# A change to a kernel

A Trainium2 kernel in raw Bass. Each change is traced through the code before it is run; then its result is given, and at the end why.

## The inputs

From the reference program:

~~~python
D_MODEL = 1024
BATCH = 1
SEQ = 1024
DEPTH = 1
DEC_BATCH = 8
DEC_SEQ = 1
PAST_LEN = 8192
PAGE_SIZE = 128
HEAD_DIM = 64
D_MIX = D_MODEL
N_Q_HEADS = 8
N_KV_HEADS = 2
Q_PER_KV = N_Q_HEADS // N_KV_HEADS
D_ATTN = N_Q_HEADS * HEAD_DIM
D_KV = N_KV_HEADS * HEAD_DIM
D_CONV = D_MIX - D_ATTN
WINDOW = 128
ATT_BLOCK = 128
CONV_WIDTH = 31
CONV_STATE = CONV_WIDTH - 1
D_IN = D_ATTN + 2 * D_KV + 2 * D_CONV
N_KEYS = 128
N_EXPERTS = N_KEYS * N_KEYS
PEER_HEADS = 8
PEER_TOPK = 16
D_KEY = 256
D_HALF = D_KEY // 2
PEER_CHUNK = 256
D_PLE = 256
EPS = 1e-6
NEG = -1e30
kernel_name = 'hymba_conformer_swa_peer_step'
_drawn_inputs = setup_inputs
def setup_inputs(seed: int = 0) -> dict:
    key = jax.random.key(seed)
    ks = jax.random.split(key, 26)
    nrm = lambda k, shape, s: s * jax.random.normal(k, shape, jnp.float32)
    L = DEPTH
    return {
        'x_prompt': nrm(ks[0], (BATCH, SEQ, D_MODEL), 1.0),
        'x_sample': nrm(ks[1], (DEC_BATCH, DEC_SEQ, D_MODEL), 1.0),
        'cache_k': nrm(ks[2], (L, DEC_BATCH, WINDOW, N_KV_HEADS, HEAD_DIM), 1.0),
        'cache_v': nrm(ks[3], (L, DEC_BATCH, WINDOW, N_KV_HEADS, HEAD_DIM), 1.0),
        'state_conv': nrm(ks[4], (L, DEC_BATCH, CONV_STATE, D_CONV), 0.5),
        'p_prompt': nrm(ks[5], (L, BATCH, SEQ, D_PLE), 1.0),
        'p_sample': nrm(ks[6], (L, DEC_BATCH, DEC_SEQ, D_PLE), 1.0),
        'norm_mix': 1.0 + nrm(ks[7], (L, D_MODEL), 0.01),
        'w_in': nrm(ks[8], (L, D_MODEL, D_IN), D_MODEL ** -0.5),
        'q_gain': 1.0 + nrm(ks[9], (L, HEAD_DIM), 0.01),
        'k_gain': 1.0 + nrm(ks[10], (L, HEAD_DIM), 0.01),
        'attn_sinks': nrm(ks[11], (L, N_Q_HEADS), 0.5),
        'conv_dw_w': nrm(ks[12], (L, CONV_WIDTH, D_CONV), CONV_WIDTH ** -0.5),
        'conv_dw_b': nrm(ks[13], (L, D_CONV), 0.01),
        'conv_ln_g': 1.0 + nrm(ks[14], (L, D_CONV), 0.01),
        'conv_ln_b': nrm(ks[15], (L, D_CONV), 0.01),
        'w_out': nrm(ks[16], (L, D_MIX, D_MODEL), D_MIX ** -0.5),
        'norm_ffn': 1.0 + nrm(ks[17], (L, D_MODEL), 0.01),
        'peer_wq': nrm(ks[18], (L, D_MODEL, PEER_HEADS * D_KEY), D_MODEL ** -0.5),
        'peer_sub_keys': nrm(ks[19], (L, 2, N_KEYS, D_HALF), D_HALF ** -0.5),
        'peer_u': nrm(ks[20], (L, N_EXPERTS, D_MODEL), D_MODEL ** -0.5),
        'peer_v': nrm(ks[21], (L, N_EXPERTS, D_MODEL), PEER_HEADS ** -0.5),
        'norm_ple': 1.0 + nrm(ks[22], (L, D_MODEL), 0.01),
        'w_ple_proj': nrm(ks[23], (L, D_PLE, D_MODEL), D_PLE ** -0.5),
        'w_ple_gate': nrm(ks[24], (L, D_MODEL, D_MODEL), D_MODEL ** -0.5),
    }
def setup_inputs(seed=0):
    import zlib
    import numpy as np
    out = dict(_drawn_inputs(seed))
    spreads = {}
    factors = {'norm_mix': 4.67,
     'q_gain': 8.0,
     'k_gain': 5.15,
     'conv_dw_b': 3.571,
     'conv_ln_g': 21.601,
     'conv_ln_b': 18.775,
     'norm_ffn': 12.784,
     'norm_ple': 200.0,
     'attn_sinks': 33.562}
    for name, (base, spread) in spreads.items():
        noise = np.random.default_rng([zlib.crc32(name.encode()), seed]).standard_normal(out[name].shape)
        drawn = base * np.exp(spread * noise) if base else spread * noise
        out[name] = __import__('jax').numpy.asarray(drawn.astype(out[name].dtype))
    for name, factor in factors.items():
        out[name] = (out[name] * factor).astype(out[name].dtype)
    return out
~~~

## The kernel

This version passes the check below. Parts that the changes do not touch are left out, as marked.

~~~python
import concourse.bass as bass
from concourse import mybir
from contextlib import ExitStack
F32 = mybir.dt.float32
U32 = mybir.dt.uint32
ALU = mybir.AluOpType
ACT = mybir.ActivationFunctionType
AX = mybir.AxisListType
P = 128
D = 1024
KD = D // P
SEQ = 1024
NT = SEQ // P
NB = 8
# ... lines 15 to 17 left out
CONV = D - QW
CT = CONV // P
TAPS = 31
HIST = TAPS - 1
# ... lines 22 to 28 left out
ARENA = 52900
BANK = 512
PH = 8
TOPK = 16
NKEY = 128
CHOICES = PH * TOPK
# ... lines 35 to 38 left out
MOST_LISTS = 4
DIAGS = 4
# ... lines 41 to 49 stand in the diff
    query0=(None, None, None, 4, 14), query1=(None, None, None, 4, 14), query2=(None, None, None, 6, 16), query3=(None, None, None, 6, 16),
# ... lines 51 to 60 stand in the diff
    return p if q == 0 else len(START) + (q - 1) * len(STEADY) + p
def part_of_row(t, k):
    return max(p for p, (head, _) in enumerate(parts_of(t)) if head * TOPK <= k)
def parts_at(t, j, stage):
    if t == 0:
        for p, at in enumerate(START_AT[stage]):
# ... lines 67 to 74 stand in the diff
    return k % 5 == 0 or k == CHOICES - 1
def v_turn(k):
    return sum(by_vector(i) == by_vector(k) for i in range(k))
PE_ROWS = sum(not by_vector(k) for k in range(CHOICES))
DVE_ROWS = CHOICES - PE_ROWS
# ... lines 80 to 88 left out
TURN, S_TURN = count_turns()
class Chain:
    def __init__(self, eng, sem, base=0):
        self.eng, self.sem, self.base, self.n = eng, sem, base, 0
    def link(self, ins):
        self.n += 1
        ins.then_inc(self.sem, 1)
        self.eng.wait_ge(self.sem, self.base + self.n)
def carve(arena, start):
    at = [start]
# ... lines 99 to 109 left out
    take.at = at
# ... lines 111 to 113 left out
def hymba_step(nc, x_prompt, x_sample, cache_k, cache_v, state_conv, p_prompt, p_sample, norm_mix, w_in,
# ... lines 115 to 118 left out
    with ExitStack() as ctx:
        def sb(name, shape, dt=F32):
            return ctx.enter_context(nc.sbuf_tensor(name, shape, dt))
        ident = sb("ident", [P, P])
        eps = sb("eps", [P, 1])
        norm_cols = sb("norm_cols", [P, 2, KD])
        arena = sb("arena", [P, ARENA])
# ... lines 126 to 128 left out
        ahead.at[0] = AHEAD
        ranking = dict(
            wq_main=wq_main,
            wq_last=ahead(2 * PH * P),
            hq=ahead(D),
# ... lines 134 to 138 left out
        for name in ("wq_in", "rank_rows_in", "xq_landed", "xq_rms", "hn_ready", "hnT_ready", "hT_copied", "keysT_ready",
                     "keysT_copied", "act_rank_step", "dve_rank_step"):
            ranking[name] = ctx.enter_context(nc.semaphore(name))
        x1 = nc.dram_tensor("x1", (NT + 1, P, D), F32, kind="Internal").ap()
# ... lines 143 to 148 left out
def mixer(nc, ident, eps, norm_cols, arena, x1, x_prompt, x_sample, cache_k, cache_v, state_conv, norm_mix, w_in,
# ... lines 150 to 154 left out
    with ExitStack() as ctx:
        def sem(name):
            return ctx.enter_context(nc.semaphore(name))
        ZB = ctx.enter_context(nc.psum_tensor("ZB", [P, 4 * BANK], F32))
        TB = ctx.enter_context(nc.psum_tensor("TB", [P, 4 * BANK], F32))
# ... lines 160 to 173 left out
        gluT = take(CT, HIST + P)
# ... lines 175 to 179 left out
        acc = take(CT, P)
# ... lines 181 to 183 left out
        chan = take(CT, TAPS + 3)
        norm_rows = take(P)
# ... lines 186 to 195 left out
        take.at[0] = s_take.at[0]
# ... lines 197 to 201 left out
        hist = hT.rearrange("p a b -> p (a b)")[:, 0:CT * NB * TAPS].rearrange("p (c b j) -> p c b j", c=CT, b=NB)
        prod = squares[:, 0:CT * NB * TAPS].rearrange("p (c b j) -> p c b j", c=CT, b=NB)
        assert take.at[0] <= ARENA, take.at[0]
# ... lines 205 to 207 left out
        top, ntop, esink = stat[:, 33:41], stat[:, 41:49], stat[:, 49:57]
        more = take(64)
# ... lines 210 to 215 stand in the diff
        window_cleared = sem("window_cleared")
        x_landed, res_landed, x1_stored = sem("x_landed"), sem("x_res_landed"), sem("x1_stored")
# ... lines 218 to 223 left out
        conv_done, c_ready, cvar_ready, crms_ready = sem("conv_done"), sem("conv_tok_ready"), sem("conv_var_ready"), sem("conv_rms_ready")
# ... lines 225 to 228 left out
        act_step, dve_step, act_on, dve_on, pool_on = sem("act_step"), sem("dve_step"), sem("act_on"), sem("dve_on"), sem("pool_on")
# ... lines 230 to 241 left out
        def _(sp):
            def load_x(t):
                sp.wait_ge(xn_ready, t)
                sp.dma_start(x_in, x_prompt[0, bass.ds(t * P, P), :]).then_inc(x_landed, 16)
# ... lines 246 to 365 left out
        def _(act):
# ... lines 367 to 383 left out
            def conv_affine(t, R):
                act.wait_ge(lnT_ready, t + 1)
                for c in range(CT):
                    scale, shift = chan[:, c, TAPS + 1:TAPS + 2], chan[:, c, TAPS + 2:TAPS + 3]
                    src = TB[:, 2 * BANK + c * P:2 * BANK + c * P + R]
# ... lines 389 to 445 left out
            nc.scalar.activation(keysT[:, :, P], TB[:, QW:QW + NB], ACT.Copy).then_inc(kT_new, 1)
            act.wait_ge(kT_ready, 1)
            nc.scalar.activation(keysT[:, :, 0:P], ZB[:, 0:NB * P].rearrange("p (b k) -> p b k", k=P), ACT.Copy).then_inc(kT_copied, 1)
# ... lines 449 to 459 left out
            nc.scalar.activation(new_T[0:NB, 0:rows], TB[0:NB, 2 * BANK:2 * BANK + rows], ACT.Copy).then_inc(pT_copied, 1)
# ... lines 461 to 470 left out
            Chain(act, ranking["act_rank_step"]).link(nc.scalar.activation(
                ranking["hT"].rearrange("p a b -> p (a b)"), xq, ACT.Square, accum_out=small[:, 0:1]))
            nc.scalar.activation(small[:, 1:2], small[:, 0:1], ACT.Sqrt, bias=eps[:, :], scale=1.0 / D).then_inc(ranking["xq_rms"], 1)
            act.wait_ge(ranking["hnT_ready"], 1)
            nc.scalar.activation(ranking["hT"], TB[:, 0:D].rearrange("p (k t) -> p k t", t=P), ACT.Copy).then_inc(ranking["hT_copied"], 1)
# ... lines 476 to 483 stand in the diff
            def x_norm(t, R, steps):
                dve.wait_ge(squared, t + 1)
                steps.link(nc.vector.reciprocal(rstd[0:R, :], rms[0:R, :]))
                nc.vector.tensor_scalar(xn[0:R, :], x_in[0:R, :], rstd[0:R, :], None, ALU.mult).then_inc(xn_ready, 1)
            def x_gain(t, R):
                dve.wait_ge(xT_ready, t + 1)
                TT(hT[:, :, 0:R], ZB[:, 0:D].rearrange("p (k t) -> p k t", k=KD)[:, :, 0:R],
                   norm_cols[:, 0, :].unsqueeze(2).to_broadcast([P, KD, R]), ALU.mult).then_inc(hT_ready, 1)
            def qk_sums(t, R):
                dve.wait_ge(qk_squared, t + 1)
                nc.vector.tensor_reduce(ss10[0:R, :], squares[0:R, 0:QW + KW].rearrange("p (h d) -> p h d", d=HD), AX.X,
                                        ALU.add).then_inc(qk_summed, 1)
            def heads_and_glu(t, R, steps):
# ... lines 497 to 509 left out
                TT(k_out, k_out, kg[0:R, :].unsqueeze(1).to_broadcast([R, KV, HD]), ALU.mult).then_inc(qk_ready, 1)
                dve.wait_ge(sig_ready, t + 1)
                TT(glu[0:R, :], ZB[0:R, ZA:ZA + CONV], gate[0:R, :], ALU.mult).then_inc(glu_ready, 1)
# ... lines 513 to 516 left out
            def conv_norm(t, R, steps):
# ... lines 518 to 523 left out
                nc.vector.tensor_scalar(xn[0:R, 0:CONV], TB[0:R, BANK:2 * BANK], mv[0:R, 0:1], rstd_c[0:R, :], ALU.subtract,
                                        ALU.mult).then_inc(ln_ready, 1)
            def silu(t, R):
                dve.wait_ge(cy_ready, t + 1)
                TT(mixedT[:, GROUP:KD, 0:R], conv_y[:, :, 0:R], conv_s[:, :, 0:R], ALU.mult).then_inc(mix_ready, 1)
            def residual(t, R, bank=2):
# ... lines 530 to 548 stand in the diff
                dve.wait_ge(bias_set, t + 1)
                flat = probs.rearrange("p h k -> p (h k)")
                steps.link(nc.vector.scalar_tensor_tensor(out=flat, in0=TB[:, :], scalar=HD ** -0.5,
                                                          in1=bias.rearrange("p h k -> p (h k)"), op0=ALU.mult, op1=ALU.add))
                steps.link(nc.vector.tensor_reduce(top[:, :], probs[:, :, :], AX.X, ALU.max))
                steps.link(TT(top[:, :], top[:, :], sinks[:, :], ALU.max))
                steps.link(TT(dsink[:, :], sinks[:, :], top[:, :], ALU.subtract))
                nc.vector.tensor_scalar(ntop[:, :], top[:, :], -1.0, None, ALU.mult).then_inc(m_ready, 1)
# ... lines 557 to 571 stand in the diff
                heads_and_glu(t + 1, next_rows, steps)
                silu(t, P)
# ... lines 574 to 581 stand in the diff
            x_gain(0, P)
            dve.wait_ge(const_in, (3 + NB) * 16)
            dve.wait_ge(window_cleared, 3)
            qk_sums(0, P)
# ... lines 586 to 592 stand in the diff
            with dve.Fori(1, NT - 2) as t:
                prompt_tile(t, P, P)
# ... lines 595 to 601 stand in the diff
            steps.link(nc.vector.scalar_tensor_tensor(out=s_probs, in0=TB[0:rows, 0:SKEYS], scalar=HD ** -0.5,
                                                      in1=sbias[0:rows, 0:SKEYS], op0=ALU.mult, op1=ALU.add))
            steps.link(nc.vector.tensor_reduce(top[0:rows, 0:1], s_probs, AX.X, ALU.max))
            steps.link(TT(top[0:rows, 0:1], top[0:rows, 0:1], s0, ALU.max))
            steps.link(TT(dsink[0:rows, 0:1], s0, top[0:rows, 0:1], ALU.subtract))
            nc.vector.tensor_scalar(ntop[0:rows, 0:1], top[0:rows, 0:1], -1.0, None, ALU.mult).then_inc(m_ready, 1)
            dve.wait_ge(hist_ready, 1)
            steps.link(TT(prod, hist, chan[:, :, 0:TAPS].unsqueeze(2).to_broadcast([P, CT, NB, TAPS]), ALU.mult))
            steps.link(nc.vector.tensor_reduce(acc[:, :, 0:NB], prod, AX.X, ALU.add))
            TT(acc[:, :, 0:NB], acc[:, :, 0:NB], chan[:, :, TAPS:TAPS + 1].to_broadcast([P, CT, NB]), ALU.add).then_inc(conv_done, 1)
# ... lines 612 to 615 left out
            nc.vector.tensor_scalar(new_rows[0:rows, 0:NB], own[0:rows, :], s_probs[:, P:P + 1], None, ALU.mult).then_inc(p_ready, 1)
# ... lines 617 to 622 left out
            nc.vector.scalar_tensor_tensor(out=xq, in0=xq, scalar=small[:, 2:3], in1=ranking["gain"], op0=ALU.mult,
                                           op1=ALU.mult).then_inc(ranking["hn_ready"], 1)
            residual(t, R, bank=0)
        @block.tensor
        def _(pe):
# ... lines 628 to 739 left out
            for g in range(2):
                for c in range(CT):
                    at = 2 * BANK + (g * CT + c) * P
# ... lines 743 to 776 left out
def experts(nc, ident, eps, norm_cols, arena, main_end, ahead_end, x1, p_prompt, p_sample, peer_uv,
            w_ple_proj, w_ple_gate, ranking, y_prompt, y_sample):
    wq_main, wq_last, wq_in = ranking["wq_main"], ranking["wq_last"], ranking["wq_in"]
    hq, gain, keysT, hT, small = (ranking[n] for n in ("hq", "gain", "keysT", "hT", "small"))
    hq_landed, hq_rms, hn_ready, hnT_ready, hT_copied = (ranking[n] for n in (
        "xq_landed", "xq_rms", "hn_ready", "hnT_ready", "hT_copied"))
    with ExitStack() as ctx:
        def sem(name):
            return ctx.enter_context(nc.semaphore(name))
        QB = ctx.enter_context(nc.psum_tensor("QB", [P, 2 * BANK], F32))
        XP = ctx.enter_context(nc.psum_tensor("XP", [P, 2 * BANK], F32))
        VA = ctx.enter_context(nc.psum_tensor("VA", [P, 2 * BANK], F32))
# ... lines 789 to 819 left out
        xf = take(D)
# ... lines 821 to 829 left out
        h_bc = wq_main.rearrange("p k n -> p (k n)")[:, 0:NB * D].rearrange("p (n d) -> p n d", d=D)
        s_ple = wq_main.rearrange("p k n -> p (k n)")[0:NB, NB * D:(NB + 1) * D]
# ... lines 832 to 838 left out
        x2T = hT
# ... lines 840 to 846 stand in the diff
        gate_shifted, gexp_ready, gates_ready = sem("gate_shifted"), sem("gate_exp_ready"), sem("gates_ready")
        landed = [sem(f"rows_landed{i}") for i in range(RING)]
        dots_ready, vp_used, vd_used = sem("dots_ready"), sem("v_rows_used_pe"), sem("v_rows_used_dve")
        weights_ready, diag_ready = sem("weights_ready"), sem("diag_ready")
        xf_landed, xs_landed = sem("xf_landed"), sem("sample_x_landed")
        p_landed, x2_ready, x2_rms = sem("p_landed"), sem("x2_ready"), sem("x2_rms")
# ... lines 853 to 859 stand in the diff
        s_listed, s_second_landed, s_chosen_ready = sem("sample_lists_ready"), sem("sample_second_landed"), sem("sample_chosen_ready")
        sg_shifted, sg_exp, s_gates_ready = sem("sample_gate_shifted"), sem("sample_gate_exp"), sem("sample_gates_ready")
        rstd_ready, half_sig, half_ready = sem("x2_rstd_ready"), sem("gate_half_copied"), sem("y_half_ready")
        act_step, dve_step, pool_step = sem("b_act_step"), sem("b_dve_step"), sem("b_pool_step")
        def order(f):
            return {LAST: NT, SAMPLE: LAST}.get(f, f)
        def slot(turn):
            return turn % RING
        def landing(turn):
# ... lines 869 to 882 left out
        def v_row(turn):
            return rows[slot(turn)][:, D:ROW]
# ... lines 885 to 890 left out
        def _(sp):
            def load_rank(q):
                sp.wait_ge(h_placed, q)
                sp.wait_ge(hnT_ready, q)
                sp.dma_start(hq, x1[q]).then_inc(hq_landed, 16)
# ... lines 896 to 902 left out
            def load_x(f):
                sp.dma_start(xf, x1[f]).then_inc(xf_landed, 16)
            def store(f):
                sp.wait_ge(y_ready, order(f) + 1)
                if f == SAMPLE:
                    sp.dma_start(y_sample[:, 0, :], hq[0:NB, :]).then_inc(y_stored, 16)
                else:
                    sp.dma_start(y_prompt[0, f * P:(f + 1) * P, :], xf).then_inc(y_stored, 16)
# ... lines 911 to 915 left out
            for t in range(1, NT):
                load_rank(t + 1)
                if t == LAST:
                    load_p(t)
                store(t - 1)
                sp.wait_ge(y_stored, t * 16)
# ... lines 922 to 946 stand in the diff
                sp.wait_ge(half_ready, half + 1)
                sp.dma_start(y_prompt[0, LAST * P:SEQ, cols], xf[:, cols]).then_inc(y_stored, 16)
            sp.wait_ge(y_stored, (NT + 2) * 16)
        @block.gpsimd
        def _(pool):
            nc.gpsimd.iota(iota16, [[1, TOPK]], base=0, channel_multiplier=0,
                           allow_small_or_imprecise_dtypes=True).then_inc(const_made, 1)
            steps = Chain(pool, pool_step)
# ... lines 955 to 957 left out
            def gather(turn, index):
                if turn >= RING:
                    pool.wait_ge(*freed[turn - RING])
                nc.gpsimd.indirect_dma_start(rows[slot(turn)], None, peer_uv, bass.IndirectOffsetOnAxis(ap=index, axis=0)
                                             ).then_inc(landed[slot(turn)], 16)
            for t in range(NT):
                for j in range(CHOICES):
                    if t == LAST and j in SAMPLE_AT:
                        pool.wait_ge(idxT_landed, 16)
# ... lines 967 to 972 left out
        def _(act):
# ... lines 974 to 1004 left out
            def row_weight(t, k):
                dot = dots[:, k:k + 1]
                act.wait_ge(dots_ready, t * CHOICES + k + 1)
                steps.link(nc.scalar.activation(dot, dot, ACT.Gelu))
                if k == 0 or part_of_row(t, k) != part_of_row(t, k - 1):
                    act.wait_ge(gates_ready, part_no(t, part_of_row(t, k)) + 1)
                nc.scalar.activation(dot, dot, ACT.Copy, scale=gates[:, t % 2, k:k + 1]).then_inc(weights_ready, 1)
                if by_vector(k):
                    return
                n = pe_count(t, k)
                if n >= DIAGS:
                    act.wait_ge(vp_used, n - DIAGS + 1)
                act.wait_ge(weights_ready, t * CHOICES + k + 1)
                nc.scalar.activation(diag[:, n % DIAGS, :], ident[:, :], ACT.Copy, scale=dot).then_inc(diag_ready, 1)
# ... lines 1019 to 1031 left out
            def take_pT(f, R):
                act.wait_ge(pT_ready, f + 1)
                nc.scalar.activation(pT[:, :, 0:R], QB[:, 0:2 * P].rearrange("p (k t) -> p k t", t=P)[:, :, 0:R],
                                     ACT.Copy).then_inc(pT_copied, 1)
            def take_ple(f, R):
# ... lines 1037 to 1039 left out
                nc.scalar.activation(ple_rows(f, R), QB[0:R, :], ACT.Copy).then_inc(ple_copied, 1)
            def gate_sigmoid(f, R):
                act.wait_ge(fin_ready, 2 * order(f) + 2)
                act.wait_ge(rstd_ready, order(f) + 1)
                nc.scalar.activation(QB[0:R, :], QB[0:R, :], ACT.Sigmoid, scale=rstd2[0:R, :]).then_inc(fin_copied, 1)
            def gate_half(half):
                cols = slice(half * BANK, (half + 1) * BANK)
                act.wait_ge(fin_ready, 2 * order(LAST) + 1 + half)
                act.wait_ge(rstd_ready, order(LAST) + 1)
                nc.scalar.activation(QB[:, cols], QB[:, cols], ACT.Sigmoid, scale=rstd2).then_inc(half_sig, 1)
            def sample_queries():
                act.wait_ge(sq_ready, CHUNKS)
                nc.scalar.activation(s_q.rearrange("p (s b h) -> p s b h", s=2, b=NB),
                                     QB[:, 0:2 * SLISTS].rearrange("p (h s b) -> p s b h", s=2, b=NB), ACT.Copy).then_inc(sq_copied, 1)
            def sample_scores():
                act.wait_ge(ssc_ready, 1)
                act.wait_ge(lists_read, part_no(LAST, len(STEADY) - 1) + 1)
                nc.scalar.activation(scores[:, 0:NKEY], QB[:, BANK:BANK + NKEY], ACT.Copy).then_inc(ssc_copied, 1)
# ... lines 1058 to 1064 left out
            for t in range(NT):
# ... lines 1066 to 1073 stand in the diff
                        take_scores(*qp)
                    for qp in parts_at(t, j, "exp"):
# ... lines 1076 to 1086 stand in the diff
                            take_pT(t, P)
# ... lines 1088 to 1096 stand in the diff
                        if j == 73:
                            sample_scores()
# ... lines 1099 to 1111 stand in the diff
                    if t == LAST and j in SAMPLE_AT:
                        sample_weight(SAMPLE_AT.index(j))
            row_weight(LAST, CHOICES - 1)
            x2_square(LAST, P)
            gate_half(0)
            gate_half(1)
        TT = nc.vector.tensor_tensor
        @block.vector
        def _(dve):
            steps = Chain(dve, dve_step)
            def normalise(q):
                dve.wait_ge(hq_rms, q + 1)
                steps.link(nc.vector.reciprocal(rstd, rms))
                nc.vector.scalar_tensor_tensor(out=hq, in0=hq, scalar=rstd, in1=gain, op0=ALU.mult,
                                               op1=ALU.mult).then_inc(hn_ready, 1)
# ... lines 1127 to 1165 left out
            def name_experts(q, p, side):
# ... lines 1167 to 1180 left out
                if side:
                    nc.vector.scalar_tensor_tensor(out=chosen[:, q % 2, picks], in0=first_key[:, 0:n], scalar=float(NKEY),
                                                   in1=second_key[:, 0:n], op0=ALU.mult, op1=ALU.add).then_inc(chosen_ready, 1)
            def normalise_gates(q, p):
# ... lines 1185 to 1190 left out
                TT(per_head, per_head, sums[:, these].unsqueeze(2).to_broadcast([P, heads, TOPK]),
                   ALU.mult).then_inc(gates_ready, 1)
            def dot(t, k):
                turn = TURN[t, k]
                if k == 0:
                    dve.wait_ge(h_placed, t + 1)
                dve.wait_ge(*landing(turn))
                nc.vector.tensor_tensor_reduce(out=u_row(turn), in0=u_row(turn), in1=HP[:, :], scale=1.0, scalar=0.0, op0=ALU.mult,
                                               op1=ALU.add, accum_out=dots[:, k:k + 1]).then_inc(dots_ready, 1)
            def add_row(t, k):
                turn, n = TURN[t, k], dve_count(t, k)
                weight = dots[:, k:k + 1]
                dve.wait_ge(weights_ready, t * CHOICES + k + 1)
                if v_turn(k) == 0:
# ... lines 1205 to 1217 stand in the diff
                dve.wait_ge(x2_rms, order(f) + 1)
                if order(f):
                    dve.wait_ge(fin_copied, order(f))
                nc.vector.reciprocal(rstd2[0:R, :], rms2[0:R, :]).then_inc(rstd_ready, 1)
            def finish_half(half):
                cols = slice(half * BANK, (half + 1) * BANK)
                dve.wait_ge(half_sig, half + 1)
                steps.link(TT(ple[:, cols], ple[:, cols], QB[:, cols], ALU.mult))
                TT(xf[:, cols], xf[:, cols], ple[:, cols], ALU.add).then_inc(half_ready, 1)
            def sample_lists():
                values, indices = s_lists[:, 0:TOPK], s_lists[:, TOPK:]
                dve.wait_ge(ssc_copied, 1)
# ... lines 1230 to 1255 left out
            def finish_gain(f, R):
                dve.wait_ge(x2T_ready, order(f) + 1)
                TT(x2T[:, :, 0:R], QB[:, :].rearrange("p (k t) -> p k t", t=P)[:, :, 0:R],
                   norm_cols[:, 1, :].unsqueeze(2).to_broadcast([P, KD, R]), ALU.mult).then_inc(x2T_copied, 1)
            def finish_sum(f, R):
# ... lines 1261 to 1264 left out
                TT(x, x, ple_rows(f, R), ALU.add).then_inc(y_ready, 1)
# ... lines 1266 to 1275 left out
            for t in range(NT):
                f, q = t - 1, t + 1
                for j in range(CHOICES):
# ... lines 1279 to 1287 left out
                                normalise_gates(*qp)
# ... lines 1289 to 1306 stand in the diff
                            sample_lists()
                        if j == 77:
                            sample_pairs()
# ... lines 1310 to 1330 stand in the diff
                    dot(t, j)
# ... lines 1332 to 1338 stand in the diff
            finish_half(0)
            finish_half(1)
        @block.tensor
        def _(pe):
            def transpose(out, src, rows_):
                return nc.tensor.transpose(out, src, ident[0:rows_, 0:rows_])
            def turn_h(q):
                pe.wait_ge(hn_ready, q + 1)
                pe.wait_ge(sc_copied, part_no(q, 0))
                if q == SAMPLE:
                    pe.wait_ge(ple_copied, LAST + 1)
# ... lines 1350 to 1353 left out
                last.then_inc(hnT_ready, 1)
            def query(q, p, a):
# ... lines 1356 to 1360 left out
                at, m = n % 2 * BANK + a * P, 2 * head + a
# ... lines 1362 to 1374 left out
            def add_row(t, k):
                turn, n = TURN[t, k], pe_count(t, k)
                if v_turn(k) == 0 and t:
                    pe.wait_ge(x2_ready, t)
                pe.wait_ge(diag_ready, n + 1)
                for c in range(0, D, BANK):
                    last = nc.tensor.matmul(VA[:, c:c + BANK], diag[:, n % DIAGS, :], v_row(turn)[:, c:c + BANK],
                                            start=v_turn(k) == 0, stop=v_turn(k) == PE_ROWS - 1)
                last.then_inc(vp_used, 1)
# ... lines 1384 to 1390 stand in the diff
                    pe.wait_ge(sc_copied, part_no(f + 1, len(STEADY) - 1) + 1)
                for k in range(2):
                    last = transpose(QB[:, k * P:k * P + R], p_rows[0:R, k * P:(k + 1) * P], R)
                last.then_inc(pT_ready, 1)
            def ple_product(f, R):
                pe.wait_ge(pT_copied, f + 1)
                for c in range(0, D, BANK):
                    for k in range(2):
                        last = nc.tensor.matmul(QB[0:R, c:c + BANK], pT[:, k, 0:R], w_ple[:, k, c:c + BANK], start=(k == 0), stop=(k == 1))
                last.then_inc(ple_ready, 1)
            def turn_x2(f, R):
                pe.wait_ge(x2_ready, order(f) + 1)
# ... lines 1403 to 1412 left out
            def sample_queries(chunk):
                pe.wait_ge(hT_copied, SAMPLE + 1)
# ... lines 1415 to 1418 left out
                last.then_inc(sq_ready, 1)
# ... lines 1420 to 1425 left out
            def gate_products(f, R):
                for c in range(0, D, BANK):
# ... lines 1428 to 1433 left out
                key_scores(0, p)
# ... lines 1435 to 1441 stand in the diff
                            query(*qp, a)
                    for qp in parts_at(t, j, "key_scores"):
                        key_scores(*qp)
                    if t:
# ... lines 1446 to 1448 left out
                            pe.wait_ge(w_fin_in, 2 * 16)
                        for piece in range(8):
# ... lines 1451 to 1473 stand in the diff
                            turn_p(t, P)
# ... lines 1475 to 1478 left out
                    if j and not by_vector(j - 1):
                        add_row(t, j - 1)
                    if t == LAST and j in SAMPLE_AT:
                        n = SAMPLE_AT.index(j)
                        pe.wait_ge(cols_ready, n + 1)
                        if n == 0:
                            pe.wait_ge(ple_copied, SAMPLE + 1)
# ... lines 1486 to 1513 left out
~~~

## The check

Each version is built for the chip and then run in the instruction-level simulator with its race detector on. The run must end, and the outputs must be finite and agree with the reference within bounds. A version can fail by a data race, a semaphore race, a deadlock, NaN or inf, wrong values, a read of memory that it has not written, or a refusal by the build. The simulator fills memory that was never written with NaN and refuses most reads of bytes that still belong to an earlier tile.

## Change 1, to the kernel above

~~~diff
--- before.py
+++ after.py
@@ -41,9 +41,10 @@
 LAST = NT - 1
 SAMPLE = NT
 SLISTS = NB * PH
-SAMPLE_AT = tuple(range(92, 92 + 2 * NB, 2))
+SAMPLE_AT = tuple(range(95, 95 + 2 * NB, 2))
 CHUNKS = 16
 ROW = 2 * D
+X_AT = 44
 START = ((0, 1), (1, 1), (2, 2), (4, 2), (6, 2))
 STEADY = ((0, 2), (2, 2), (4, 2), (6, 2))
 START_AT = dict(
@@ -51,10 +52,10 @@
     q_copy=(None, None, None, 8, 18), key_scores=(None, None, None, 9, 19), sc_copy=(None, None, 1, 10, 23),
     lists0=(None, None, 5, 20, 35), lists1=(None, None, 6, 22, 37), pairs0=(None, None, 8, 25, 40), pairs1=(None, None, 10, 27, 42),
     exp=(None, 0, 11, 28, 44), names0=(None, 0, 13, 30, 45), names1=(None, 0, 14, 32, 48))
-RANK_AT = (38, 62, 86, 110)
-RANK_FIRST_AT = (42, 64, 87, 110)
+RANK_AT = (42, 64, 86, 108)
 DELAY = dict(query0=0, query1=2, query2=4, query3=6, q_copy=8, key_scores=10, sc_copy=12, lists0=14, lists1=17, pairs0=20, pairs1=23,
              exp=25, names0=26, names1=29)
+LAST_PART_DELAY = dict(DELAY, pairs0=30, pairs1=33, exp=35, names0=36, names1=39)
 def parts_of(q):
     return START if q == 0 else STEADY
 def part_no(q, p):
@@ -67,8 +68,8 @@
             if at == j:
                 yield 0, p
     for p in range(len(STEADY)):
+        at = RANK_AT[p] + (LAST_PART_DELAY if p == len(STEADY) - 1 else DELAY)[stage]
         for q in (t, t + 1):
-            at = (RANK_FIRST_AT if q == 1 else RANK_AT)[p] + DELAY[stage]
             if 0 < q < NT and (q - 1) * CHOICES + at == t * CHOICES + j:
                 yield q, p
 def by_vector(k):
@@ -210,6 +211,7 @@
         den, rden = more[:, 0:8], more[:, 8:16]
         bn6, mv, rms_c, rstd_c, dsink = more[:, 16:22], more[:, 22:24], more[:, 24:25], more[:, 25:26], more[:, 26:34]
         assert take.at[0] <= AHEAD, take.at[0]
+        products = arena[:, ARENA - P * TAPS:ARENA].rearrange("p (t j) -> p t j", j=TAPS)
         const_made, const_in, out_w_in = sem("const_made"), sem("const_in"), sem("w_out_in")
         win_in = [sem(f"w_in_in{k}") for k in range(KD)]
         rows_in, cols_T, cols_made = sem("const_rows_in"), sem("const_cols_T"), sem("const_cols_made")
@@ -476,8 +478,8 @@
             act.wait_ge(ranking["keysT_ready"], 1)
             nc.scalar.activation(ranking["keysT"], TB[:, 3 * BANK:3 * BANK + 2 * P].rearrange("p (s k) -> p s k", s=2),
                                  ACT.Copy).then_inc(ranking["keysT_copied"], 1)
-        FIRST_TAPS, EARLY_TAPS = 7, 7
-        D_FIRST, D_STEPS = 4 + FIRST_TAPS, 42
+        FIRST_STEPS = 2
+        D_FIRST, D_STEPS = 4 + FIRST_STEPS, 20
         TT = nc.vector.tensor_tensor
         @block.vector
         def _(dve):
@@ -530,19 +532,14 @@
                 dve.wait_ge(o_ready, t + 1)
                 dve.wait_ge(res_landed, (t + 1) * 16)
                 TT(x_res[0:R, :], ZB[0:R, bank * BANK:(bank + 2) * BANK], x_res[0:R, :], ALU.add).then_inc(x1_ready, 1)
-            def conv_tap(j):
-                for c in range(CT):
-                    src, w = gluT[:, c, j:j + P], chan[:, c, j:j + 1]
-                    if j == 0:
-                        last = nc.vector.tensor_scalar(acc[:, c, :], src, w, chan[:, c, TAPS:TAPS + 1], ALU.mult, ALU.add)
-                    else:
-                        last = nc.vector.scalar_tensor_tensor(out=acc[:, c, :], in0=src, scalar=w, in1=acc[:, c, :],
-                                                              op0=ALU.mult, op1=ALU.add)
-                return last
-            def first_taps(t, steps):
+            def conv_chunk(c, steps):
+                line = gluT[:, c, 0:P]
+                windows = bass.AP(tensor=line.tensor, offset=line.offset, ap=[list(line.ap[0]), [1, P], [1, TAPS]])
+                steps.link(TT(products, windows, chan[:, c, 0:TAPS].unsqueeze(1).to_broadcast([P, P, TAPS]), ALU.mult))
+                steps.link(nc.vector.tensor_reduce(acc[:, c, :], products, AX.X, ALU.add))
+            def first_chunk(t, steps):
                 dve.wait_ge(gluT_copied, t + 1)
-                for j in range(FIRST_TAPS):
-                    steps.link(conv_tap(j))
+                conv_chunk(0, steps)
             def prompt_tile(t, next_rows, norm_rows, first=False):
                 steps = Chain(dve, dve_step, t * D_STEPS + D_FIRST)
                 dve.wait_ge(s_ready, t + 1)
@@ -557,15 +554,14 @@
                 x_gain(t + 1, next_rows)
                 if not first:
                     residual(t - 1, P)
-                for j in range(FIRST_TAPS, FIRST_TAPS + EARLY_TAPS):
-                    steps.link(conv_tap(j))
+                conv_chunk(1, steps)
                 dve.wait_ge(e_ready, t + 1)
                 steps.link(TT(den[:, :], den[:, :], esink[:, :], ALU.add))
                 steps.link(nc.vector.reciprocal(rden[:, :], den[:, :]))
                 TT(probs[:, :, :], probs[:, :, :], rden[:, :].unsqueeze(2).to_broadcast([P, HEADS, WIN]), ALU.mult).then_inc(p_ready, 1)
-                for j in range(FIRST_TAPS + EARLY_TAPS, TAPS - 1):
-                    steps.link(conv_tap(j))
-                conv_tap(TAPS - 1).then_inc(conv_done, 1)
+                conv_chunk(2, steps)
+                conv_chunk(3, steps)
+                TT(acc[:, :, :], acc[:, :, :], chan[:, :, TAPS].unsqueeze(2).to_broadcast([P, CT, P]), ALU.add).then_inc(conv_done, 1)
                 steps.link(nc.vector.tensor_copy(gluT[:, :, 0:HIST], gluT[:, :, P:P + HIST]))
                 qk_sums(t + 1, next_rows)
                 conv_norm(t, P, steps)
@@ -574,8 +570,8 @@
                 if norm_rows:
                     gluT_copy(t + 1)
                     x_norm(t + 2, norm_rows, steps)
-                    first_taps(t + 1, steps)
-                assert steps.n == (D_STEPS if norm_rows else D_STEPS - 1 - FIRST_TAPS), steps.n
+                    first_chunk(t + 1, steps)
+                assert steps.n == (D_STEPS if norm_rows else D_STEPS - 1 - FIRST_STEPS), steps.n
             steps = Chain(dve, dve_step)
             dve.wait_ge(cols_made, 2)
             x_norm(0, P, steps)
@@ -586,7 +582,7 @@
             heads_and_glu(0, P, steps)
             gluT_copy(0)
             x_norm(1, P, steps)
-            first_taps(0, steps)
+            first_chunk(0, steps)
             dve.wait_ge(const_made, 3)
             assert steps.n == D_FIRST, steps.n
             prompt_tile(0, P, P, first=True)
@@ -595,7 +591,7 @@
             prompt_tile(NT - 2, P, NB)
             prompt_tile(NT - 1, NB, 0)
             t, R, rows = NT, NB, HEADS * NB
-            steps = Chain(dve, dve_step, t * D_STEPS + D_FIRST - 1 - FIRST_TAPS)
+            steps = Chain(dve, dve_step, t * D_STEPS + D_FIRST - 1 - FIRST_STEPS)
             dve.wait_ge(s_ready, t + 1)
             dve.wait_ge(sbias_in, NB * 16)
             s0 = sink_rows[0:rows, :]
@@ -840,7 +836,6 @@
         ssq, rms, rstd, ssq2, rms2, rstd2 = (small[:, i:i + 1] for i in range(4, 10))
         choice_dram = nc.dram_tensor("sample_choices", (NB, CHOICES), U32, kind="Internal").ap()
         gates_dram = nc.dram_tensor("sample_gates", (NB, CHOICES), F32, kind="Internal").ap()
-        h_dram = nc.dram_tensor("sample_h", (NB, D), F32, kind="Internal").ap()
         const_made, w_fin_in = sem("b_const_made"), sem("w_finish_in")
         q_ready, q_copied, sc_ready, sc_copied = sem("q_ready"), sem("q_copied"), sem("key_scores_ready"), sem("key_scores_copied")
         lists_read, chosen_ready = sem("lists_read"), sem("chosen_ready")
@@ -853,7 +848,8 @@
         x2T_ready, x2T_copied, pT_ready, pT_copied = sem("x2T_ready"), sem("x2T_copied"), sem("pT_ready"), sem("pT_copied")
         ple_ready, ple_copied, fin_ready, fin_copied = sem("ple_ready"), sem("ple_copied"), sem("gate_product_ready"), sem("gate_copied")
         y_ready, y_stored = sem("y_ready"), sem("y_stored")
-        s_stored, hbc_landed, idxT_landed, gT_landed = (sem(n) for n in ("sample_scratch_stored", "sample_h_landed", "sample_idx_landed", "sample_gates_landed"))
+        s_stored, idxT_landed, gT_landed = (sem(n) for n in ("sample_scratch_stored", "sample_idx_landed", "sample_gates_landed"))
+        h_spread, hbc_ready = sem("sample_h_spread"), sem("sample_h_copied")
         cols_ready, dots8_ready, s_added = sem("weight_cols_ready"), sem("sample_dots_ready"), sem("sample_added")
         h_placed = sem("h_placed")
         sq_ready, sq_copied, ssc_ready, ssc_copied = (sem(n) for n in ("sample_q_ready", "sample_q_copied", "sample_scores_ready", "sample_scores_copied"))
@@ -922,25 +918,19 @@
                 load_x(t)
                 if t < LAST:
                     load_p(t)
-            sp.wait_ge(hn_ready, SAMPLE + 1)
-            sp.dma_start(h_dram, hq[0:NB, :]).then_inc(s_stored, 16)
             load_p(SAMPLE)
-            sp.wait_ge(s_stored, 16)
-            sp.wait_ge(hnT_ready, SAMPLE + 1)
-            sp.dma_start(hq[0:NB, :], x1[SAMPLE, 0:NB, :]).then_inc(xs_landed, 16)
-            sp.wait_ge(sq_ready, CHUNKS)
-            for n in range(NB):
-                sp.dma_start(h_bc[:, n, :], h_dram[n].partition_broadcast(P)).then_inc(hbc_landed, 16)
             sp.wait_ge(s_listed, 1)
             sp.dma_start(s_second[0:SLISTS, :], s_lists[SLISTS:2 * SLISTS, :]).then_inc(s_second_landed, 16)
             sp.wait_ge(s_chosen_ready, 1)
             sp.dma_start(choice_dram.rearrange("b (h k) -> (b h) k", k=TOPK), s_chosen[0:SLISTS, :]).then_inc(s_stored, 16)
-            sp.wait_ge(s_stored, 2 * 16)
+            sp.wait_ge(s_stored, 16)
             sp.dma_start(idxT, choice_dram.rearrange("n c -> c n"), allow_slow_non_contiguous=True).then_inc(idxT_landed, 16)
             sp.wait_ge(s_gates_ready, 1)
             sp.dma_start(gates_dram.rearrange("b (h k) -> (b h) k", k=TOPK), s_gates[0:SLISTS, :]).then_inc(s_stored, 16)
-            sp.wait_ge(s_stored, 3 * 16)
+            sp.wait_ge(s_stored, 2 * 16)
             sp.dma_start(gatesT, gates_dram.rearrange("n c -> c n"), allow_slow_non_contiguous=True).then_inc(gT_landed, 16)
+            sp.wait_ge(h_spread, NB)
+            sp.dma_start(hq[0:NB, :], x1[SAMPLE, 0:NB, :]).then_inc(xs_landed, 16)
             store(SAMPLE)
             for half in range(2):
                 cols = slice(half * BANK, (half + 1) * BANK)
@@ -1066,8 +1056,8 @@
                 f, q = t - 1, t + 1
                 for j in range(CHOICES):
                     if t and j == 0:
+                        row_weight(t - 1, CHOICES - 1)
                         place_h(t)
-                        row_weight(t - 1, CHOICES - 1)
                     for qp in parts_at(t, j, "q_copy"):
                         take_queries(*qp)
                     for qp in parts_at(t, j, "sc_copy"):
@@ -1076,11 +1066,11 @@
                         exponentials(*qp)
                     if t and j == 3:
                         x2_square(f, P)
-                    if t and j == 25:
+                    if t and j == 27:
                         gate_sigmoid(f, P)
-                    if j == 29:
+                    if j == 33:
                         rank_norm(q)
-                    if j == (40 if t == 0 else 36):
+                    if j == 40:
                         take_hT(q)
                     if t < LAST:
                         if j == 125:
@@ -1088,9 +1078,9 @@
                         if j == 127:
                             take_ple(t, P)
                     else:
-                        if j == 30:
+                        if j == 34:
                             take_pT(LAST, P)
-                        if j == 33:
+                        if j == 36:
                             take_ple(LAST, P)
                         if j == 71:
                             sample_queries()
@@ -1099,13 +1089,16 @@
                         if j == 78:
                             act.wait_ge(sg_shifted, 1)
                             nc.scalar.activation(s_gates[0:SLISTS, :], s_gates[0:SLISTS, :], ACT.Exp).then_inc(sg_exp, 1)
-                        if j == 84:
+                        if 76 <= j < 76 + NB:
+                            act.wait_ge(h_spread, j - 75)
+                            nc.scalar.activation(h_bc[:, j - 76, :], QB[:, :], ACT.Copy).then_inc(hbc_ready, 1)
+                        if j == 87:
                             take_pT(SAMPLE, NB)
-                        if j == 88:
+                        if j == 90:
                             take_ple(SAMPLE, NB)
-                        if j == 111:
+                        if j == 113:
                             x2_square(SAMPLE, NB)
-                        if j == 122:
+                        if j == 125:
                             gate_sigmoid(SAMPLE, NB)
                     if j:
                         row_weight(t, j - 1)
@@ -1205,13 +1198,14 @@
                     nc.vector.tensor_scalar(XP[:, :], v_row(turn), weight, None, ALU.mult).then_inc(vd_used, 1)
                 else:
                     dve.wait_ge(vd_used, n)
-                    nc.vector.scalar_tensor_tensor(out=XP[:, :], in0=v_row(turn), scalar=weight, in1=XP[:, :],
+                    nc.vector.scalar_tensor_tensor(out=xf if k == CHOICES - 1 else XP[:, :], in0=v_row(turn), scalar=weight, in1=XP[:, :],
                                                    op0=ALU.mult, op1=ALU.add).then_inc(vd_used, 1)
-            def finish_x(f):
+            def add_x(f):
+                dve.wait_ge(xf_landed, (f + 1) * 16)
+                dve.wait_ge(vd_used, f * DVE_ROWS + sum(by_vector(k) for k in range(X_AT - 2)))
+                steps.link(TT(XP[:, :], XP[:, :], xf, ALU.add))
+            def finish_x2(f):
                 dve.wait_ge(vd_used, (f + 1) * DVE_ROWS)
-                dve.wait_ge(xf_landed, (f + 1) * 16)
-                steps.link(TT(xf, XP[:, :], xf, ALU.add))
-            def finish_x2(f):
                 dve.wait_ge(vp_used, (f + 1) * PE_ROWS)
                 TT(xf, VA[:, :], xf, ALU.add).then_inc(x2_ready, 1)
             def finish_rstd(f, R):
@@ -1289,18 +1283,18 @@
                     if t == 0 and j == 3:
                         normalise_gates(0, 1)
                     if t:
-                        if j == 1:
+                        if j == 0:
                             add_row(f, CHOICES - 1)
-                            finish_x(f)
-                        if j == 2:
                             finish_x2(f)
                         if j == 5:
                             finish_rstd(f, P)
                         if j == 6:
                             finish_gain(f, P)
-                        if j == 27:
+                        if j == 31:
                             finish_sum(f, P)
-                    if j == 31:
+                    if j == X_AT:
+                        add_x(t)
+                    if j == 35:
                         normalise(q)
                     if t == LAST:
                         if j == 74:
@@ -1310,21 +1304,20 @@
                         if j == 80:
                             sample_names()
                             sample_gates()
-                        if j == 110:
+                        if j == 112:
                             x = x_rows(SAMPLE, NB)
                             dve.wait_ge(s_added, NB)
                             dve.wait_ge(xs_landed, 16)
                             TT(x, QB[0:NB, :], x, ALU.add).then_inc(x2_ready, 1)
-                        if j == 112:
+                        if j == 115:
                             finish_rstd(SAMPLE, NB)
-                        if j == 113:
                             finish_gain(SAMPLE, NB)
-                        if j == 124:
+                        if j == 127:
                             finish_sum(SAMPLE, NB)
                         if j in SAMPLE_AT:
                             n = SAMPLE_AT.index(j)
                             turn = S_TURN[n]
-                            dve.wait_ge(hbc_landed, NB * 16)
+                            dve.wait_ge(hbc_ready, NB)
                             dve.wait_ge(*landing(turn))
                             nc.vector.tensor_tensor_reduce(out=u_row(turn), in0=u_row(turn), in1=h_bc[:, n, :], scale=1.0, scalar=0.0,
                                                            op0=ALU.mult, op1=ALU.add, accum_out=dots8[:, n:n + 1]).then_inc(dots8_ready, 1)
@@ -1332,7 +1325,6 @@
                     if j >= 2 and by_vector(j - 2):
                         add_row(t, j - 2)
             add_row(LAST, CHOICES - 1)
-            finish_x(LAST)
             finish_x2(LAST)
             finish_gain(LAST, P)
             finish_rstd(LAST, P)
@@ -1384,7 +1376,7 @@
             def turn_p(f, R):
                 pe.wait_ge(p_landed, (f + 1) * 16)
                 if f == SAMPLE:
-                    pe.wait_ge(ssc_copied, 1)
+                    pe.wait_ge(hbc_ready, NB)
                 elif f == LAST:
                     pe.wait_ge(y_ready, LAST)
                 else:
@@ -1435,7 +1427,7 @@
             for t in range(NT):
                 f, q = t - 1, t + 1
                 for j in range(CHOICES):
-                    if j == (38 if t == 0 else 34):
+                    if j == 38:
                         turn_h(q)
                     for a in range(MOST_LISTS):
                         for qp in parts_at(t, j, f"query{a}"):
@@ -1451,23 +1443,33 @@
                             if j == 8 + 2 * piece:
                                 gate_product(f, P, piece // 4 * BANK, piece % 4 * 2, 2)
                     if t == LAST:
-                        if j == 28:
+                        if j == 33:
                             turn_p(LAST, P)
-                        if j == 31:
+                        if j == 35:
                             ple_product(LAST, P)
                         for chunk in range(CHUNKS):
-                            if j == 38 + 2 * chunk:
+                            if j == 40 + 2 * chunk:
                                 sample_queries(chunk)
                         if j == 72:
                             sample_scores()
-                        if j == 82:
+                        if 75 <= j < 75 + NB:
+                            n = j - 75
+                            if n == 0:
+                                pe.wait_ge(ssc_copied, 1)
+                            else:
+                                pe.wait_ge(hbc_ready, n)
+                            for c in range(0, D, BANK):
+                                last = nc.tensor.matmul(QB[:, c:c + BANK], ident[0:NB, n:n + 1].to_broadcast([NB, P]), hq[0:NB, c:c + BANK],
+                                                        start=True, stop=True)
+                            last.then_inc(h_spread, 1)
+                        if j == 85:
                             turn_p(SAMPLE, NB)
-                        if j == 86:
+                        if j == 88:
                             ple_product(SAMPLE, NB)
-                        if j == 111:
+                        if j == 113:
                             turn_x2(SAMPLE, NB)
                         for quarter in range(4):
-                            if j == 114 + 2 * quarter:
+                            if j == 116 + 2 * quarter:
                                 gate_product(SAMPLE, NB, quarter // 2 * BANK, quarter % 2 * 4, 4)
                     else:
                         if j == 123:
~~~

### Trace

1. The diff, in order.
 - Constants: `SAMPLE_AT` becomes 95..109 and `X_AT = 44` is new. `RANK_AT` is one schedule for every tile, and the last part gets `LAST_PART_DELAY`.
 - Mixer: `products` is laid on the arena tail. The taps become per-channel-tile multiply and reduce, with `FIRST_STEPS=2, D_STEPS=20`.
 - Experts: `h_dram` and `hbc_landed` go; `h_spread` and `hbc_ready` come in. SP's sample block is reordered.
 - ACT: `row_weight` moves before `place_h`, copies QB to `h_bc` are added, and several positions move.
 - DVE: `add_x` is new, the final vector row writes `xf`, and `finish_x2` moves to j=0.
 - PE: `hq` spreads into QB at j=75..82, and positions move.

2. `line = gluT[:, c, 0:P]` with dims `[1,P],[1,TAPS]` reads positions 0..127+30=157. A row of gluT has HIST+P=158, so it stays inside. Dim 0 is kept from the parent, so partitions come from dim 0, which is the SBUF operand rule of the Trainium skill. Output t sums gluT[t+j]*w[j], the sum the old taps made.

3. Who else owns the `products` bytes? They are 128*31=3968 floats, elements 48932..52899. The mixer's takes end by `assert take.at[0] <= AHEAD`. The early ranking buffers start at AHEAD, and their printed sizes include 2048 for `wq_last` and 1024 for `hq`. `wq_main` at 7*2048=14336 matches `w_in`'s 8*1792, which suggests an overlay rather than further tail use. The value of AHEAD and the remaining sizes are left out, so the end cannot be formed. No printed line puts another buffer in the tail.

4. Are the DVE links enough? Each multiply links before its reduce, and each reduce links before the next multiply overwrites `products`. The bias add follows the linked reduce of chunk 3 and increments `conv_done` once per tile. `chan[:, :, TAPS].unsqueeze(2)` is [P,4,1], broadcast to [P,4,128]. The copy of gluT's history follows linked readers.

5. Count of links: the old tile had 7+16+7=30 tap links out of 42, leaving 12. The new one has 2+2+2+2=8, giving 20. The last prompt tile does 18, but the assert says D_STEPS-1-FIRST_STEPS=17. The old pair was 42-1-7=34, where dropping 7 taps leaves 35 and the missing `x_norm` link accounts for the other one. Without `norm_rows`, both `x_norm` (one link) and the first chunk drop, so 20-1-2=17 holds. The sample base, t*20+6-3, matches.

6. Could `first_chunk` hit unready data? `gluT_copied` is awaited, and `window_cleared` precedes it at the start. It writes acc 0 after `conv_norm`, where the first taps also wrote acc.

7. Ranking schedule. For t=0, steady part 0 starts at 42: its queries run at 42..48, q_copy at 50 and lists at 56. The START parts finish by 48. Middle parts have their lists at 78 and 100, with the preceding names at 71 and 93. The last part has its queries at 108..114, sc_copy at 120 and lists at 122/125. Pairs fall at 138/141, exp at 143 and names at 144/147, meaning j=10, 13, 15, 16 and 19 of the next tile. `for q in (t, t+1)` catches those with q=t, t=LAST included. Part 3 serves rows from 96, and its gates are wanted at about 97, so j=19 is early enough.

8. `add_x` at j=44 needs vector rows k<42: 0,5,..,40, nine rows. Row 40 was added at j=42, and the wait is t*DVE_ROWS+9. The add is linked, and row 45 is issued at j=47. Is `xf` loaded? SP stores f after `finish_sum` at j=31 and then loads t, and `xf_landed >= (t+1)*16` is awaited. No cycle: load_rank(t+1) in front of it needs only `h_placed` t+1 and `hnT_ready` t+1. `load_x(0)` is in left-out lines.

9. Row 127 writes `xf` from XP. It waits `vd_used` n, and `xf`'s last reader `add_x` was linked. `finish_x2` waits `vd_used` (f+1)*DVE_ROWS, then all PE rows. The next tile's row 0 overwrites XP at j=2, after that wait. The x term is added once, inside XP.

10. ACT at j=0: `row_weight(t-1,127)` waits for the last dot, then `place_h(t)` runs. DVE at j=0 issues `add_row(f,127)` before `dot(t,0)`. It needs the weight, which ACT now makes before `place_h`. PE's row 126 was issued at its own j=127 with the diag from ACT j=127.

11. Spread: the stationary is `ident[0:NB, n:n+1]` broadcast to [8,128] and the moving operand is `hq[0:8, 512 cols]`. The output is [128,512], one bank each, with `start=True`, and every partition gets row n. `hq` was normalised and its transpose waited `hn_ready` SAMPLE+1 earlier on PE. SP overwrites `hq` only after `h_spread >= 8`.

12. QB turnover: n=0 waits `ssc_copied`, and the bank 0 query copy came before that on ACT. n>=1 waits `hbc_ready` n, and ACT j=76+n waits `h_spread` n+1. Both waits stand before that turn's row work. ACT 76 needs PE 75, and PE 76 needs ACT 76: no cycle. Does `h_bc` overwrite `wq_main` while it is being read? ACT's `sample_queries` waited `sq_ready` CHUNKS at j=71, before the first copy.

13. `turn_p(SAMPLE)` at 85 waits all eight copies. Then come take_pT at 87, the product at 88 and the copy at 90. PE at 95 waits `ple_copied` before accumulating in QB. Sample dots wait `hbc_ready` 8.

14. Sample end: the last turn is 109, and DVE 112 waits `s_added` 8 and `xs_landed`. ACT and PE at 113 wait on it, DVE 115 waits on both, PE gate pieces run 116..122, ACT at 125 and DVE at 127. Each edge points forward.

15. For LAST: `finish_sum` at 31, PE turn_p at 33 (waits `y_ready`), ACT at 34, PE at 35, ACT at 36. `turn_h` at 38 waits `ple_copied`; normalise at 35 follows rank_norm at 33. ACT take_hT at 40 serves PE chunk 0 at 40, before row 39 on both.

16. `s_stored` now counts 16 then 32, and each wait covers all DMAs issued by then. The removed waits were on `hn_ready`, `hnT_ready` and `sq_ready`. The first two are covered because PE, which increments `h_spread`, passed `turn_h` first. The third is covered by step 12.

17. Weighing: no printed line yields a fault. The riskiest new access is `products` on the arena tail, bounded below only by hidden sizes. Its own reuse closes with `steps.link`. Next is the QB spread, closed by `pe.wait_ge(hbc_ready, n)`. The forecast is a pass.

Verdict before the run: it passes the check (chance of passing: 77 in 100).

### Result

The version passed the check. It also gave the right result on a Trainium2 chip.

## Why change 1 passed

A near version was refused by the build:

~~~text
AssertionError: tensor_tensor: in0 and in1 cannot both be in PSUM; an instruction reads at most one non-scalar input from PSUM (copy one to SBUF first)
  line 148, in hymba_step: experts(nc, ident, eps, norm_cols, arena, main_end, ahead.at[0], x1, p_prompt[0], p_sample[0],
  line 1112, in experts: @block.vector
  line 1288, in _: finish_x2(f)
  line 1210, in finish_x2: TT(xf, VA[:, :], XP[:, :], ALU.add).then_inc(x2_ready, 1)
~~~

From that version to this one:

~~~diff
--- before.py
+++ after.py
@@ -1199,5 +1199,5 @@
                 else:
                     dve.wait_ge(vd_used, n)
-                    nc.vector.scalar_tensor_tensor(out=XP[:, :], in0=v_row(turn), scalar=weight, in1=XP[:, :],
+                    nc.vector.scalar_tensor_tensor(out=xf if k == CHOICES - 1 else XP[:, :], in0=v_row(turn), scalar=weight, in1=XP[:, :],
                                                    op0=ALU.mult, op1=ALU.add).then_inc(vd_used, 1)
             def add_x(f):
@@ -1208,5 +1208,5 @@
                 dve.wait_ge(vd_used, (f + 1) * DVE_ROWS)
                 dve.wait_ge(vp_used, (f + 1) * PE_ROWS)
-                TT(xf, VA[:, :], XP[:, :], ALU.add).then_inc(x2_ready, 1)
+                TT(xf, VA[:, :], xf, ALU.add).then_inc(x2_ready, 1)
             def finish_rstd(f, R):
                 dve.wait_ge(x2_rms, order(f) + 1)
~~~

The easiest place to break is the merge of the three parts of x2: vector-row sum in `XP`, matrix-row sum in `VA`, and the loaded x in `xf`. `XP` and `VA` are both PSUM tensors. The deciding rule comes from the message: an instruction reads at most one non-scalar input from PSUM. The Trainium skill's PSUM page agrees and adds that the chip reads a second such input as zeros without an error.

This version meets it at every step. `TT(XP[:, :], XP[:, :], xf, ALU.add)` pairs PSUM with SBUF. The last vector row uses `out=xf if k == CHOICES - 1 else XP[:, :]`, with `in0=v_row(turn)` in SBUF and only `in1=XP[:, :]` in PSUM. That moves the finished sum, x included, to SBUF. `TT(xf, VA[:, :], xf, ALU.add)` then reads one PSUM tensor.

The near version kept the last row in `XP` and called `TT(xf, VA[:, :], XP[:, :], ALU.add)`; the build refused exactly that line.

Order also holds. `add_x` waits for `xf_landed` and nine vector rows and is linked before row 45. `finish_x2` waits for `(f + 1) * DVE_ROWS` and `(f + 1) * PE_ROWS` before reading.

The trace in hindsight. The forecast was right. Steps 8 and 9 decided the central merge: nine rows before `add_x`, x added once, all 27 vector rows awaited per tile. Neither is false. Step 5 holds one false count: the last prompt tile does not make 18 links, since without `norm_rows` it drops the `x_norm` link and the two of the first chunk, which leaves 17, as the same step then finds. Step 9 closed the order but did not count PSUM inputs in the new `finish_x2`, which is the rule the near version broke; its operands were never tested for legality.

Step 3 rested on left-out lines: AHEAD, the remaining sizes, and an inferred 7*2048 for `wq_main`. Step 8 left `load_x(0)` open. The passing run settles both for this build. It also bears out the link counts of step 5 (20, and 17 without `norm_rows`) and the QB turnover of step 12.

To carry over. When a change moves or drops the step that merges two PSUM accumulators, list the memory of each tensor input in every rewritten VectorE instruction and require at most one in PSUM. Then check that the SBUF copy of the sum is complete before the merge reads it.
